# A change to a kernel

A Trainium2 kernel in Tile. Each change is traced through the code before it is run; then its result is given, and at the end why.

## The inputs

From the reference program:

~~~python
D_MODEL = 1024
BATCH = 1
SEQ = 1024
DEPTH = 2
MEM_LEN = 256
HEAD_DIM = 64
N_MIX_HEADS = D_MODEL // HEAD_DIM
N_MEM_HEADS = 4
N_TOK_HEADS = N_MIX_HEADS - N_MEM_HEADS
TOK_WIDTH = N_TOK_HEADS * HEAD_DIM
MEM_WIDTH = N_MEM_HEADS * HEAD_DIM
MIX_WIDTH = TOK_WIDTH + MEM_WIDTH
Q_LORA = 384
KV_LORA = 256
QK_NOPE = 64
QK_ROPE = 32
V_DIM = HEAD_DIM
QK_DIM = QK_NOPE + QK_ROPE
ROPE_THETA = 10000.0
Q_BLOCK = 128
CONV_W = 4
LRU_C = 8.0
N_LRU_BLOCKS = N_TOK_HEADS
LRU_BLOCK = TOK_WIDTH // N_LRU_BLOCKS
ALPHA = (2.0 * DEPTH) ** 0.25
BETA = (8.0 * DEPTH) ** -0.25
NORM_EPS = 1e-6
N_MLA = (DEPTH + 1) // 2
N_LRU = DEPTH // 2
MLA_IN = Q_LORA + KV_LORA + QK_ROPE + MIX_WIDTH + MEM_WIDTH
LRU_IN = TOK_WIDTH + MIX_WIDTH + MEM_WIDTH
kernel_name = "hybrid_mla_rglru_memory_deepnorm"
~~~

The reference program's inputs, by name, type and shape:

~~~text
x: float32 [1, 1024, 1024]
mem: float32 [1, 256, 1024]
positions: int32 [1, 1024]
mla_w_in: float32 [1, 1024, 1952]
mla_q_norm: float32 [1, 384]
mla_w_uq: float32 [1, 384, 1152]
mla_kv_norm: float32 [1, 256]
mla_w_ukv: float32 [1, 256, 1536]
lru_w_in: float32 [1, 1024, 2048]
lru_conv_w: float32 [1, 4, 768]
lru_conv_b: float32 [1, 768]
lru_w_rgate: float32 [1, 12, 64, 64]
lru_b_rgate: float32 [1, 768]
lru_w_igate: float32 [1, 12, 64, 64]
lru_b_igate: float32 [1, 768]
lru_lambda: float32 [1, 768]
w_mem_kv: float32 [2, 1024, 512]
w_out: float32 [2, 1024, 1024]
ln_g: float32 [2, 1024]
ln_b: float32 [2, 1024]
~~~

## The kernel

This version passes the check below. Parts that the changes do not touch are left out, as marked.

~~~python
import math
from contextlib import ExitStack
import numpy as np
import concourse.bass as bass
import concourse.tile as tile
from concourse import mybir
from concourse._compat import with_exitstack
F32 = mybir.dt.float32
F32R = mybir.dt.float32r
I32 = mybir.dt.int32
BF16 = mybir.dt.bfloat16
AF = mybir.ActivationFunctionType
ALU = mybir.AluOpType
AX = mybir.AxisListType
PSUM = bass.MemoryType.PSUM
DRAM = bass.MemoryType.DRAM
S = 1024
ALPHA = (2.0 * 2) ** 0.25
EPS = 1e-6
MAGIC = 12582912.0
INV_FREQ = [
    '0x1.0000000000000p+0', '0x1.1feb340000000p-1', '0x1.43d1360000000p-2', '0x1.6c310e0000000p-3',
# ... lines 23 to 26 left out
def _twopi_parts():
    rest, parts = 2.0 * math.pi, []
    for _ in range(4):
        e = math.floor(math.log2(rest))
        q = 2.0 ** (e - 11)
        p = math.floor(rest / q) * q
        parts.append(p)
        rest -= p
    return parts
@with_exitstack
def hybrid_kernel(ctx: ExitStack, tc: tile.TileContext, io):
    nc = tc.nc
    PE, ACT, DVE, POOL, SP = nc.tensor, nc.scalar, nc.vector, nc.gpsimd, nc.sync
    stop = io.get("stop", 99)
    main = ctx.enter_context(tc.tile_pool(name="main", bufs=1))
    small = ctx.enter_context(tc.tile_pool(name="small", bufs=2))
    psum = ctx.enter_context(tc.tile_pool(name="psum", bufs=1, space=PSUM))
    dram = ctx.enter_context(tc.tile_pool(name="dram", bufs=1, space=DRAM))
    def open_pool(name, side="left"):
        p = tc.tile_pool(name=name, bufs=1, reuse_waits="tile", side=side)
        return p, p.__enter__()
    def close_pool(h):
        h[0].__exit__(None, None, None)
    ident = main.tile([128, 128], F32, name="ident")
    cmask = main.tile([128, 128], BF16, name="cmask")
    vecs = main.tile([128, 53], F32, name="vecs")
    R16 = main.tile([128, S], F32R, name="R16")
    R17 = main.tile([128, S], F32R, name="R17")
    GA = [main.tile([128, S], F32, name=f"GA{i}") for i in range(4)]
    Pf = [main.tile([128, 512], F32, name=f"Pf{i}") for i in range(4)]
    Of = [main.tile([128, S], F32, name=f"Of{i}") for i in range(2)]
    wf = [main.tile([128, S], F32, name=f"wf{i}") for i in range(2)]
    bank = [psum.tile([128, 512], F32, name=f"bank{i}") for i in range(8)]
    pr = open_pool("pr", "right")
    R = [pr[1].tile([128, S], F32R, name=f"R{i}") for i in range(12)]
    ph = [pr[1].tile([128, 512], F32R, name=f"ph{i}") for i in range(4)]
    pl = [pr[1].tile([128, 512], F32R, name=f"pl{i}") for i in range(4)]
    POOL.memset(ident, 0.0)
    POOL.affine_select(out=ident, in_=ident, pattern=[[-1, 128]], compare_op=ALU.not_equal,
                       fill=1.0, base=0, channel_multiplier=1)
    POOL.memset(cmask, 0.0)
    POOL.affine_select(out=cmask, in_=cmask, pattern=[[-1, 128]], compare_op=ALU.is_ge,
                       fill=-1e30, base=0, channel_multiplier=1)
    cmaskT = main.tile([128, 128], BF16, name="cmaskT")
    POOL.memset(cmaskT, 0.0)
    POOL.affine_select(out=cmaskT, in_=cmaskT, pattern=[[1, 128]], compare_op=ALU.is_ge,
                       fill=-1e30, base=0, channel_multiplier=-1)
    def f32(ap):
        return ap.bitcast(F32)
    def hi_copy(eng, out, in_):
        if eng is POOL:
            POOL.tensor_scalar(out=out, in0=in_, scalar1=1.0, scalar2=0.0, op0=ALU.mult, op1=ALU.add)
        elif eng is ACT:
            ACT.copy(out, in_)
        else:
            DVE.tensor_copy(out, in_)
    def split(src, hi, lo, eng):
        hi_copy(eng, hi, src)
        DVE.tensor_tensor(out=lo, in0=src, in1=f32(hi), op=ALU.subtract)
    wjob = [0]
    ring = {"hi": [R[10], R16], "lo": [R[11], R17]}
    def load_w(ap, n, eng=POOL):
        j = wjob[0]
        wjob[0] += 1
        st = wf[j % 2][:, :n]
        SP.dma_start(st, ap)
        nb = len(ring["hi"])
        hi, lo = ring["hi"][j % nb], ring["lo"][j % nb]
        split(st, hi[:, :n], lo[:, :n], eng)
        return hi, lo
    def mm3(out, parts):
        n = len(parts)
        for i, (lh, ll, rh, rl) in enumerate(parts):
            PE.matmul(out, lh, rh, start=(i == 0), stop=False)
            PE.matmul(out, lh, rl, start=False, stop=False)
            PE.matmul(out, ll, rh, start=False, stop=(i == n - 1))
    def rsqrt(v, n):
        i1 = small.tile([128, n], I32, tag=f"rq_i{n}", name="rq_i")
        y = small.tile([128, n], I32, tag=f"rq_y{n}", name="rq_y")
        t = small.tile([128, n], F32, tag=f"rq_t{n}", name="rq_t")
        DVE.tensor_scalar(out=i1, in0=v.bitcast(I32), scalar1=1, scalar2=None, op0=ALU.arith_shift_right)
        DVE.tensor_scalar(out=y, in0=i1, scalar1=-1, scalar2=0x5F3759DF, op0=ALU.mult, op1=ALU.add)
        y = y.bitcast(F32)
        for _ in range(4):
            DVE.tensor_tensor(out=t, in0=y, in1=y, op=ALU.mult)
            DVE.scalar_tensor_tensor(out=t, in0=t, scalar=-0.5, in1=v, op0=ALU.mult, op1=ALU.mult)
            DVE.scalar_tensor_tensor(out=y, in0=t, scalar=1.5, in1=y, op0=ALU.add, op1=ALU.mult)
        return y
    pa = open_pool("pa")
    xh = [pa[1].tile([128, S], F32R, name=f"xh{k}") for k in range(8)]
    xl = [pa[1].tile([128, S], F32R, name=f"xl{k}") for k in range(8)]
    G = GA + [pa[1].tile([128, S], F32, name=f"GP{i}") for i in range(4)]
    wc_slots = [(R[i][:, 0:384], R[i][:, 384:672]) for i in range(10)]
    wc_slots += [(t[:, 0:384], t[:, 384:672]) for t in (R16, R17)]
    wc_slots += [(t[0][:, 0:384], t[1][:, 0:288]) for t in (ph[0:2], ph[2:4], pl[0:2], pl[2:4])]
    wch, wcl = wc_slots[0::2], wc_slots[1::2]
    wstage = wf + Of + [pa[1].tile([128, 672], F32, name=f"ws{i}") for i in range(2)]
    def c_mm(s, k, ps):
        sl = slice(s * 128, (s + 1) * 128)
        for j, w in enumerate((384, 288)):
            out = ps[j][:, :w]
            PE.matmul(out, xh[k][:, sl], wch[k][j], start=(k == 0), stop=False)
            PE.matmul(out, xh[k][:, sl], wcl[k][j], start=False, stop=False)
            PE.matmul(out, xl[k][:, sl], wch[k][j], start=False, stop=(k == 7))
    def pair(i):
        return bank[2 * (i % 4)], bank[2 * (i % 4) + 1]
    krn = pa[1].tile([128, 8, 32], F32, name="krn")
    posi = pa[1].tile([128, 8], I32, name="posi")
    invf = pa[1].tile([128, 16], F32, name="invf")
    for k in range(8):
        if k == 0:
            for q in range(2):
                SP.dma_start(G[k][:, q * 512:(q + 1) * 512], io["xT"][k * 128:(k + 1) * 128, q * 512:(q + 1) * 512])
                if q == 0:
                    SP.dma_start(wstage[0][:, :672], io["wc"][0])
        else:
            SP.dma_start(G[k], io["xT"][k * 128:(k + 1) * 128, :])
            SP.dma_start(wstage[k % 6][:, :672], io["wc"][k])
        if k == 1:
            SP.dma_start(posi, io["posT"])
            SP.dma_start(invf, io["invf"])
            SP.dma_start(vecs, io["vecs"])
        st = wstage[k % 6][:, :672]
        if k == 0:
            for q in range(2):
                cs = slice(q * 512, (q + 1) * 512)
                split(G[k][:, cs], xh[k][:, cs], xl[k][:, cs], ACT)
                if q == 0:
                    for j, a, b in ((0, 0, 384), (1, 384, 672)):
                        split(st[:, a:b], wch[k][j], wcl[k][j], POOL)
        else:
            split(G[k], xh[k], xl[k], ACT)
            for j, a, b in ((0, 0, 384), (1, 384, 672)):
                split(st[:, a:b], wch[k][j], wcl[k][j], POOL)
        for s in range(3):
            c_mm(s, k, pair(s))
    def c_finish(s, ps):
        g = G[s]
        ACT.copy(g[:, 0:384], ps[0][:, 0:384])
        ACT.copy(g[:, 384:640], ps[1][:, 0:256])
        DVE.tensor_copy(krn[:, s, :], ps[1][:, 256:288])
        sq = small.tile([128, 2], F32, tag="sq", name="sq")
        for j, (a, b) in enumerate(((0, 384), (384, 640))):
            ACT.activation(g[:, 640:640 + b - a], g[:, a:b], AF.Square, accum_out=sq[:, j:j + 1])
        v = small.tile([128, 2], F32, tag="rms_v", name="rms_v")
        for j, n in enumerate((384, 256)):
            DVE.tensor_scalar(out=v[:, j:j + 1], in0=sq[:, j:j + 1], scalar1=1.0 / n, scalar2=EPS,
                              op0=ALU.mult, op1=ALU.add)
        y = rsqrt(v, 2)
        for j, (a, b) in enumerate(((0, 384), (384, 640))):
            DVE.tensor_scalar(out=g[:, a:b], in0=g[:, a:b], scalar1=y[:, j:j + 1], scalar2=None, op0=ALU.mult)
    for s in range(3):
        c_finish(s, pair(s))
    for s in range(3, 8):
        for k in range(8):
            c_mm(s, k, pair(s))
        c_finish(s, pair(s))
    def proj_T(ps, hi, lo, mh, ml, nk):
        for n in range(2):
            mm3(ps[n], [(hi[:, k * 128:(k + 1) * 128], lo[:, k * 128:(k + 1) * 128], mh(n)[k], ml(n)[k])
                        for k in range(nk)])
    qmem_d = [dram.tile([2, 2, 128, S], F32, name=f"qmem_d{i}") for i in range(2)]
    gate_d = dram.tile([4, 128, S], F32, name="gate_d")
    y_d = dram.tile([8, 128, S], F32, name="y_d")
    qr_d = dram.tile([3, 2, 128, S], F32, name="qr_d")
    psi = [3]
    def next_ps():
        psi[0] += 1
        return pair(psi[0])
    HALF = [slice(0, 512), slice(512, 1024)]
    def qmem_proj(layer, m, ap, mh, ml, thi, tlo):
        hi, lo = load_w(ap, S)
        ps = next_ps()
        proj_T(ps, hi, lo, mh, ml, 8)
        for n, cs in enumerate(HALF):
            ACT.copy(thi[n], ps[n])
            DVE.tensor_tensor(out=tlo[n], in0=ps[n], in1=f32(thi[n]), op=ALU.subtract)
            SP.dma_start(qmem_d[layer][m, 0][:, cs], f32(thi[n]))
            SP.dma_start(qmem_d[layer][m, 1][:, cs], f32(tlo[n]))
    for m in range(2):
        qmem_proj(0, m, io["w0"][8 + m], lambda n: [x[:, HALF[n]] for x in xh], lambda n: [x[:, HALF[n]] for x in xl],
                  ph[2 * m:2 * m + 2], pl[2 * m:2 * m + 2])
    ang = pa[1].tile([128, 8, 16], F32, name="ang")
    kk = pa[1].tile([128, 8, 16], F32, name="kk")
    kh = pa[1].tile([128, 8, 16], F32, name="kh")
    sn = pa[1].tile([128, 8, 16], F32, name="sn")
    cs_ = pa[1].tile([128, 8, 16], F32, name="cs")
    posf = pa[1].tile([128, 8], F32, name="posf")
    DVE.tensor_copy(posf, posi)
    DVE.tensor_copy(ang, posf.unsqueeze(2).broadcast_to([128, 8, 16]))
    DVE.tensor_tensor(out=ang, in0=ang, in1=invf.unsqueeze(1).broadcast_to([128, 8, 16]), op=ALU.mult)
    DVE.tensor_scalar(out=kk, in0=ang, scalar1=1.0 / (2.0 * math.pi), scalar2=MAGIC, op0=ALU.mult, op1=ALU.add)
    DVE.tensor_scalar(out=kk, in0=kk, scalar1=MAGIC, scalar2=None, op0=ALU.subtract)
    DVE.tensor_scalar(out=kh, in0=kk, scalar1=MAGIC * 2048.0, scalar2=MAGIC * 2048.0, op0=ALU.add, op1=ALU.subtract)
    DVE.tensor_tensor(out=kk, in0=kk, in1=kh, op=ALU.subtract)
    for c in _twopi_parts():
        DVE.scalar_tensor_tensor(out=ang, in0=kh, scalar=-c, in1=ang, op0=ALU.mult, op1=ALU.add)
        DVE.scalar_tensor_tensor(out=ang, in0=kk, scalar=-c, in1=ang, op0=ALU.mult, op1=ALU.add)
    DVE.tensor_scalar(out=ang, in0=ang, scalar1=3.1415925, scalar2=-3.1415925, op0=ALU.min, op1=ALU.max)
    ACT.activation(sn, ang, AF.Sin)
    DVE.scalar_tensor_tensor(out=ang, in0=ang, scalar=-1.0, in1=ang, op0=ALU.mult, op1=ALU.max)
    DVE.tensor_scalar(out=ang, in0=ang, scalar1=-1.0, scalar2=math.pi / 2, op0=ALU.mult, op1=ALU.add)
    ACT.activation(cs_, ang, AF.Sin)
    kro = pa[1].tile([128, 8, 32], F32, name="kro")
    krt = pa[1].tile([128, 8, 16], F32, name="krt")
    t1, t2 = krn[:, :, 0:16], krn[:, :, 16:32]
    DVE.tensor_tensor(out=kro[:, :, 0:16], in0=t1, in1=cs_, op=ALU.mult)
    DVE.tensor_tensor(out=krt, in0=t2, in1=sn, op=ALU.mult)
    DVE.tensor_tensor(out=kro[:, :, 0:16], in0=kro[:, :, 0:16], in1=krt, op=ALU.subtract)
    DVE.tensor_tensor(out=kro[:, :, 16:32], in0=t1, in1=sn, op=ALU.mult)
    DVE.tensor_tensor(out=krt, in0=t2, in1=cs_, op=ALU.mult)
    DVE.tensor_tensor(out=kro[:, :, 16:32], in0=kro[:, :, 16:32], in1=krt, op=ALU.add)
    cT = [(R[2 * i], R[2 * i + 1]) for i in range(5)]
    for f in range(5):
        ps = next_ps()
        hi, lo = cT[f]
        g = vecs[:, f:f + 1]
        for n, cs in enumerate(HALF):
            for s in range(4):
                PE.transpose(ps[n][:, s * 128:(s + 1) * 128], G[n * 4 + s][:, f * 128:(f + 1) * 128], ident)
            ACT.activation(hi[:, cs], ps[n], AF.Copy, scale=g)
            DVE.scalar_tensor_tensor(out=lo[:, cs], in0=ps[n], scalar=g, in1=f32(hi)[:, cs], op0=ALU.mult, op1=ALU.subtract)
    cq, ckv = cT[:3], cT[3:]
    ps = next_ps()
    krh, krl = ph[0:2], pl[0:2]
    for n in range(2):
        for s in range(4):
            PE.transpose(ps[n][0:32, s * 128:(s + 1) * 128], kro[:, n * 4 + s, :], ident)
        ACT.copy(krh[n][0:32, :], ps[n][0:32, :])
        DVE.tensor_tensor(out=krl[n][0:32, :], in0=ps[n][0:32, :], in1=f32(krh[n])[0:32, :], op=ALU.subtract)
    CT, ST = Of
    bc = lambda t: t.unsqueeze(2).broadcast_to([128, 4, 4, 16])
    sneg = krt
    DVE.tensor_scalar(out=sneg, in0=sn, scalar1=-1.0, scalar2=None, op0=ALU.mult)
    for i, (lo16, hi16, dst) in enumerate(((cs_, cs_, CT), (sneg, sn, ST))):
        ps = next_ps()
        for n, cs in enumerate(HALF):
            tb = Pf[2 * i + n]
            tv = tb.rearrange("p (s r h) -> p s r h", s=4, h=32)
            DVE.tensor_copy(tv[:, :, :, 0:16], bc(lo16[:, n * 4:n * 4 + 4]))
            DVE.tensor_copy(tv[:, :, :, 16:32], bc(hi16[:, n * 4:n * 4 + 4]))
            for s in range(4):
                PE.transpose(ps[n][:, s * 128:(s + 1) * 128], tb[:, s * 128:(s + 1) * 128], ident)
            ACT.copy(dst[:, cs], ps[n])
    for m in range(8):
        hi, lo = load_w(io["w0"][m], S)
        ps = next_ps()
        proj_T(ps, hi, lo, lambda n: [x[:, HALF[n]] for x in xh], lambda n: [x[:, HALF[n]] for x in xl], 8)
        for n, cs in enumerate(HALF):
            ACT.activation(G[m][:, cs], ps[n], AF.Silu)
        if m >= 4:
            SP.dma_start(gate_d[m - 4], G[m])
    close_pool(pa)
    pb = open_pool("pb")
    sets = [[pb[1].tile([128, S], F32R, name=f"st{i}_{j}") for j in range(4)] for i in range(4)]
    VH = [pb[1].tile([128, 1040], F32R, name=f"VH{i}") for i in range(3)]
    VL = [pb[1].tile([128, 1040], F32R, name=f"VL{i}") for i in range(3)]
    den = pb[1].tile([128, S], F32, name="den")
    den_d = dram.tile([16, 2, S], F32, name="den_d")
    for st in sets:
        for n, cs in enumerate(HALF):
            SP.dma_start(f32(st[0])[64:96, cs], f32(krh[n])[0:32, :])
            SP.dma_start(f32(st[1])[64:96, cs], f32(krl[n])[0:32, :])
        POOL.memset(f32(st[0])[96:97, :], 1.0)
    def vview(t):
        return t.rearrange("p (s e d) -> p s e d", s=8, e=2)
    for i in range(3):
        POOL.memset(f32(vview(VH[i]))[:, :, :, 64:65], 1.0)
        POOL.memset(f32(vview(VL[i]))[:, :, :, 64:65], 0.0)
    mbank = [bank[5], bank[6], bank[7]]
    mi = [0]
    def next_m():
        mi[0] += 1
        return mbank[mi[0] % 3]
    SHUF = [(i + 16) % 32 for i in range(32)]
    def c_T(t, idx):
        return [x[idx] for x in t]
    cqh, cql = c_T(cq, 0), c_T(cq, 1)
    ckh, ckl = c_T(ckv, 0), c_T(ckv, 1)
    def evac_pair(ps, p, which, cs):
        for e in range(2):
            st = sets[(2 * p + e) % 4]
            hi, lo = st[which], st[which + 1]
            src = ps[e * 64:(e + 1) * 64, :]
            ACT.copy(hi[0:64, cs], src)
            DVE.tensor_tensor(out=lo[0:64, cs], in0=src, in1=f32(hi)[0:64, cs], op=ALU.subtract)
    def rope_rows(p):
        for e in range(2):
            h = 2 * p + e
            r0 = (h % 4) * 32
            SP.dma_start(f32(sets[h % 4][2])[64:96, :], qr_d[h // 4, 0, r0:r0 + 32, :])
            SP.dma_start(f32(sets[h % 4][3])[64:96, :], qr_d[h // 4, 1, r0:r0 + 32, :])
    def qk_proj(p):
        hi, lo = load_w(io["wqk"][p], 640)
        for which, o, mh, ml, nk in ((0, 384, ckh, ckl, 2), (2, 0, cqh, cql, 3)):
            for n in range(2):
                cs = slice(n * 512, (n + 1) * 512)
                ps = next_m()
                mm3(ps, [(hi[:, o + k * 128:o + (k + 1) * 128], lo[:, o + k * 128:o + (k + 1) * 128],
                          mh[k][:, cs], ml[k][:, cs]) for k in range(nk)])
                evac_pair(ps, p, which, cs)
    def rope_proj(g):
        hi, lo = load_w(io["wqr"][g], 384)
        ps = pair(g % 2)
        proj_T(ps, hi, lo, lambda n: [x[:, HALF[n]] for x in cqh], lambda n: [x[:, HALF[n]] for x in cql], 3)
        for n, cs in enumerate(HALF):
            ta, tb = Pf[2 * n], Pf[2 * n + 1]
            DVE.tensor_tensor(out=ta, in0=ps[n], in1=CT[:, cs], op=ALU.mult)
            DVE.stream_shuffle(tb, ps[n], SHUF)
            POOL.tensor_tensor(out=tb, in0=tb, in1=ST[:, cs], op=ALU.mult)
            DVE.tensor_tensor(out=ta, in0=ta, in1=tb, op=ALU.add)
            i = 2 * (1 - g % 2) + n
            split(ta, ph[i], pl[i], ACT)
            SP.dma_start(qr_d[g, 0][:, cs], f32(ph[i]))
            SP.dma_start(qr_d[g, 1][:, cs], f32(pl[i]))
    def v_proj(g):
        hi, lo = load_w(io["wuv"][g], 512)
        for s2 in range(4):
            ps = next_m()
            for s1 in range(2):
                s = s2 * 2 + s1
                sl = slice(s * 128, (s + 1) * 128)
                mm3(ps[:, s1 * 256:(s1 + 1) * 256],
                    [(ckh[k][:, sl], ckl[k][:, sl], hi[:, k * 256:(k + 1) * 256], lo[:, k * 256:(k + 1) * 256])
                     for k in range(2)])
            mv = ps.rearrange("p (s e d) -> p s e d", s=2, e=4)
            for pp in range(2):
                b = (2 * g + pp) % 3
                oh = vview(VH[b])[:, s2 * 2:s2 * 2 + 2, :, 0:64]
                ol = vview(VL[b])[:, s2 * 2:s2 * 2 + 2, :, 0:64]
                src = mv[:, :, 2 * pp:2 * pp + 2, :]
                ACT.copy(oh, src)
                DVE.tensor_tensor(out=ol, in0=src, in1=f32(oh), op=ALU.subtract)
    def neg_max_row(mx, dst_row):
        nm = small.tile([128, 8], F32, tag="nm", name="nm")
        DVE.tensor_reduce(out=nm, in_=mx, axis=AX.X, op=ALU.max, negate=True)
        ps = next_m()
        PE.transpose(ps[0:8, 0:128], nm, ident)
        nmt = small.tile([8, 128], F32R, tag="nmt", name="nmt")
        DVE.tensor_copy(nmt, ps[0:8, 0:128])
        SP.dma_start(f32(dst_row).rearrange("o (a b) -> o a b", a=8), f32(nmt))
    def max_pass(h):
        kh_, kl_, qh_, ql_ = sets[h % 4]
        mx = small.tile([128, 8, 2], F32, tag="mx", name="mx")
        POOL.memset(mx, -3.0e38)
        for i in range(8):
            for a in range(0, (i + 1) * 128, 512):
                w = min(512, (i + 1) * 128 - a)
                out = next_m()[:, 0:w]
                PE.matmul(out, qh_[0:96, i * 128:(i + 1) * 128], kh_[0:96, a:a + w], start=True, stop=True)
                if a + w == (i + 1) * 128:
                    d = out[:, w - 128:w]
                    DVE.tensor_tensor(out=d, in0=d, in1=cmask, op=ALU.add)
                DVE.tensor_reduce(out=mx[:, i, a // 512:a // 512 + 1], in_=out, axis=AX.X, op=ALU.max)
        neg_max_row(mx, qh_[96:97, :])
    unit = [0]
    def attn_unit(scores, n, scale, blocks, pv, first, last, ops):
        u = unit[0]
        unit[0] += 1
        ps = bank[u % 3]
        pf, hi, lo = Pf[u % 4], ph[u % 4], pl[u % 4]
        scores(ps)
        if len(blocks) == 2:
            z = ps[:, 0:512].rearrange("p (a b) -> p a b", b=128)[:, 0:4:3, :]
            DVE.tensor_tensor(out=z, in0=z, in1=cmaskT.unsqueeze(1).broadcast_to([128, 2, 128]), op=ALU.add)
        elif blocks:
            DVE.tensor_tensor(out=ps[:, 0:128], in0=ps[:, 0:128], in1=cmaskT, op=ALU.add)
        ACT.activation(pf[:, :n], ps[:, :n], AF.Exp, scale=scale)
        hi_copy(POOL, hi[:, :n], pf[:, :n])
        DVE.tensor_tensor(out=lo[:, :n], in0=pf[:, :n], in1=f32(hi)[:, :n], op=ALU.subtract)
        np_ = len(pv)
        for i, (vh, vl, c0, w, q0) in enumerate(pv):
            out = ops[0:65, q0:q0 + w]
            PE.matmul(out, vh, hi[:, c0:c0 + w], start=(first and i == 0), stop=False)
            PE.matmul(out, vl, hi[:, c0:c0 + w], start=False, stop=False)
            PE.matmul(out, vh, lo[:, c0:c0 + w], start=False, stop=(last and i == np_ - 1))
    def finish_chunk(gt, e, c, ops):
        cs = slice(c * 512, (c + 1) * 512)
        y = gt[e * 64:(e + 1) * 64, cs]
        DVE.tensor_tensor(out=y, in0=ops[0:64, :], in1=y, op=ALU.mult)
        ACT.copy(den[32 * e:32 * e + 1, cs], ops[64:65, :])
    def finish_pair(gt, slot):
        rn = small.tile([128, 16], F32, tag="rn", name="rn")
        for e in range(2):
            SP.dma_start(rn[:, e * 8:(e + 1) * 8], den[32 * e:32 * e + 1, :].rearrange("o (a b) -> o a b", a=128))
        DVE.reciprocal(rn, rn)
        for e in range(2):
            SP.dma_start(den_d[slot, e].rearrange("(a b) -> a b", a=128), rn[:, e * 8:(e + 1) * 8])
        rec = Of[slot % 2]
        for e in range(2):
            SP.dma_start(rec[e * 64:(e + 1) * 64, :], den_d[slot, e:e + 1, :].broadcast_to([64, S]))
        POOL.tensor_tensor(out=gt, in0=gt, in1=rec, op=ALU.mult)
    SC = 1.0 / math.sqrt(96.0)
    def main_head(h):
        kh_, kl_, qh_, ql_ = sets[h % 4]
        p, e = h // 2, h % 2
        vh, vl = vview(VH[p % 3]), vview(VL[p % 3])
        gt = GA[p % 4]
        for c in range(2):
            ops = bank[3 + c]
            units = [([(j, 0, 512, 0)], 512, []) for j in range(4 * c)]
            j = 4 * c
            units.append(([(j, 0, 512, 0)], 512, [0]))
            units.append(([(j + 1, 0, 384, 128), (j + 3, 384, 128, 384)], 512, [0, 384]))
            units.append(([(j + 2, 0, 256, 256)], 256, [0]))
            for ui, (tl, n, blocks) in enumerate(units):
                def scores(ps):
                    for (j, c0, w, q0) in tl:
                        ks = slice(j * 128, (j + 1) * 128)
                        qs = slice(c * 512 + q0, c * 512 + q0 + w)
                        out = ps[:, c0:c0 + w]
                        PE.matmul(out, kh_[0:96, ks], ql_[0:96, qs], start=True, stop=False)
                        PE.matmul(out, kl_[0:96, ks], qh_[0:96, qs], start=False, stop=False)
                        PE.matmul(out, kh_[0:97, ks], qh_[0:97, qs], start=False, stop=True)
                attn_unit(scores, n, SC, blocks,
                          [(vh[:, j, e, :], vl[:, j, e, :], c0, w, q0) for (j, c0, w, q0) in tl],
                          ui == 0, ui == len(units) - 1, ops)
            finish_chunk(gt, e, c, ops)
        if e == 1:
            finish_pair(gt, p)
            SP.dma_start(y_d[p], gt)
            if p < 4:
                SP.dma_start(gt, gate_d[p])
    if stop < 2:
        close_pool(pb)
        return
    qk_proj(0)
    rope_proj(0)
    rope_rows(0)
    v_proj(0)
    max_pass(0)
    max_pass(1)
    rope_proj(1)
    rope_proj(2)
    mem_d = dram.tile([4, 128, S], F32, name="mem_d")
    def mem_kv():
        mTh = [R[k // 4][:, (k % 4) * 256:(k % 4 + 1) * 256] for k in range(8)]
        mTl = [R[2 + k // 4][:, (k % 4) * 256:(k % 4 + 1) * 256] for k in range(8)]
        for i in range(2):
            j = wjob[0]
            wjob[0] += 1
            SP.dma_start(wf[j % 2], io["memT"][i])
            split(wf[j % 2], R[i], R[2 + i], POOL)
        for layer in range(2):
            KH, KL = (R[4], R[5]) if layer == 0 else (R[8], R[9])
            VmH, VmL = (R[6], R[7]) if layer == 0 else (R[0], R[1])
            for m in range(2):
                hi, lo = load_w(io["wmk"][layer, m], S)
                if m == 0:
                    pk = next_m()
                out = pk[:, m * 256:(m + 1) * 256]
                mm3(out, [(hi[:, k * 128:(k + 1) * 128], lo[:, k * 128:(k + 1) * 128], mTh[k], mTl[k]) for k in range(8)])
            for e in range(2):
                src = pk[e * 64:(e + 1) * 64, 0:512].rearrange("p (m k) -> p m k", m=2)
                oh = KH[0:64, :].rearrange("p (m e k) -> p m e k", m=2, e=2)[:, :, e, :]
                ol = KL[0:64, :].rearrange("p (m e k) -> p m e k", m=2, e=2)[:, :, e, :]
                ACT.copy(oh, src)
                DVE.tensor_tensor(out=ol, in0=src, in1=f32(oh), op=ALU.subtract)
            POOL.memset(f32(KH)[64:65, :], 1.0)
            wv = [load_w(io["wmv"][layer, i], S) for i in range(2)]
            pv_ = next_m()
            for kt in range(2):
                parts = []
                for k in range(8):
                    hi, lo = wv[k // 4]
                    c = slice((k % 4) * 256, (k % 4 + 1) * 256)
                    parts.append((mTh[k][:, kt * 128:(kt + 1) * 128], mTl[k][:, kt * 128:(kt + 1) * 128], hi[:, c], lo[:, c]))
                mm3(pv_[:, kt * 256:(kt + 1) * 256], parts)
            src = pv_.rearrange("p (t h d) -> p t h d", t=2, h=4)
            oh = VmH[:, 0:520].rearrange("p (t h d) -> p t h d", t=2, h=4)
            ol = VmL[:, 0:520].rearrange("p (t h d) -> p t h d", t=2, h=4)
            ACT.copy(oh[:, :, :, 0:64], src)
            DVE.tensor_tensor(out=ol[:, :, :, 0:64], in0=src, in1=f32(oh)[:, :, :, 0:64], op=ALU.subtract)
            POOL.memset(f32(oh)[:, :, :, 64:65], 1.0)
            POOL.memset(f32(ol)[:, :, :, 64:65], 0.0)
            if layer == 1:
                SP.dma_start(mem_d[0, 0:65], f32(KH)[0:65, :])
                SP.dma_start(mem_d[1, 0:64], f32(KL)[0:64, :])
                SP.dma_start(mem_d[2, :, 0:520], f32(VmH)[:, 0:520])
                SP.dma_start(mem_d[3, :, 0:520], f32(VmL)[:, 0:520])
    def mem_max(layer, m, qh_, ql_, KH):
# ... lines 508 to 510 left out
        mx = small.tile([128, 8, 2], F32, tag="mx", name="mx")
        POOL.memset(mx, -3.0e38)
        for i4 in range(4):
            ps = next_m()
            for i2 in range(2):
                i = i4 * 2 + i2
                PE.matmul(ps[:, i2 * 256:(i2 + 1) * 256],
                          qh_[0:64, i * 128:(i + 1) * 128], KH[0:64, m * 256:(m + 1) * 256], start=True, stop=True)
            DVE.tensor_reduce(out=mx[:, i4 * 2:i4 * 2 + 2, 0:1], in_=ps.rearrange("p (a b) -> p a b", a=2),
                              axis=AX.X, op=ALU.max)
        neg_max_row(mx, qh_[64:65, :])
    def mem_main(m, qh_, ql_, KH, KL, VmH, VmL, slot, gts):
        vh = VmH[:, 0:520].rearrange("p (t h d) -> p t h d", t=2, h=4)
# ... lines 524 to 529 left out
                def scores(ps):
                    ks = slice(m * 256 + kt * 128, m * 256 + (kt + 1) * 128)
                    PE.matmul(ps, KH[0:64, ks], ql_[0:64, qs], start=True, stop=False)
                    PE.matmul(ps, KL[0:64, ks], qh_[0:64, qs], start=False, stop=False)
                    PE.matmul(ps, KH[0:65, ks], qh_[0:65, qs], start=False, stop=True)
# ... lines 535 to 537 left out
        if m % 2 == 1:
            finish_pair(gt, slot + m // 2)
            if slot == 6:
                SP.dma_start(y_d[6 + m // 2], gt)
    for h in range(12):
        p = h // 2 + 1
        if h % 2 == 0 and p < 6:
            rope_rows(p)
            qk_proj(p)
            if p % 2 == 0:
                v_proj(p // 2)
        if h == 10:
            mem_kv()
            for m in range(2):
                mem_max(0, m, sets[m][2], sets[m][3], R[4])
        if h % 2 == 1 and h < 10:
            max_pass(h + 1)
            max_pass(h + 2)
        main_head(h)
    if stop < 3:
        close_pool(pb)
        return
    for m in range(4):
        mem_main(m, sets[m % 2][2], sets[m % 2][3], R[4], R[5], R[6], R[7], 6, [GA[2], GA[3]])
        if m < 2:
            mem_max(0, m + 2, sets[m % 2][2], sets[m % 2][3], R[4])
    h_d = dram.tile([S, S], F32, name="h_d")
    def out_proj(layer, woh, wol, xres, ymm, lnt, gt, bt, after, group):
        SP.dma_start(gt, io["ln_g"][layer:layer + 1, :].broadcast_to([128, S]))
        SP.dma_start(bt, io["ln_b"][layer:layer + 1, :].broadcast_to([128, S]))
        for s0 in range(0, 8, group):
            for kh in range(2):
                for s in range(s0, s0 + group):
                    ps = pair(s)
                    ys = ymm(kh, s)
                    for n, ns in enumerate(HALF):
                        for k4, (hi, lo) in enumerate(ys):
                            k = kh * 4 + k4
                            PE.matmul(ps[n], hi, woh[k][:, ns], start=(k == 0), stop=False)
# ... lines 577 to 580 left out
    def out_ln(s, ps, xres, lnt, gt, bt, after):
        xr = lnt[s % len(lnt)]
        SP.dma_start(xr, xres[s * 128:(s + 1) * 128, :])
        st = small.tile([128, 2, 6], F32, tag="bn", name="bn")
        for n, cs in enumerate(HALF):
            DVE.scalar_tensor_tensor(out=xr[:, cs], in0=xr[:, cs], scalar=ALPHA, in1=ps[n], op0=ALU.mult, op1=ALU.add)
            DVE.bn_stats(st[:, n, :], xr[:, cs])
        mv = small.tile([128, 2], F32, tag="mv", name="mv")
        DVE.bn_aggr(mv, st)
        v = small.tile([128, 1], F32, tag="lnv", name="lnv")
        DVE.tensor_scalar(out=v, in0=mv[:, 1:2], scalar1=EPS, scalar2=None, op0=ALU.add)
        y = rsqrt(v, 1)
        DVE.scalar_tensor_tensor(out=xr, in0=xr, scalar=mv[:, 0:1], in1=gt, op0=ALU.subtract, op1=ALU.mult)
        DVE.scalar_tensor_tensor(out=xr, in0=xr, scalar=y[:, 0:1], in1=bt, op0=ALU.mult, op1=ALU.add)
        after(s, xr)
    def load_wout(layer, tiles):
        woh, wol = [], []
        for k in range(8):
            j = wjob[0]
            wjob[0] += 1
            hi, lo = tiles[2 * k][:, 0:S], tiles[2 * k + 1][:, 0:S]
            SP.dma_start(wf[j % 2], io["wout"][layer, k * 128:(k + 1) * 128, :])
            split(wf[j % 2], hi, lo, POOL)
            woh.append(hi)
            wol.append(lo)
        return woh, wol
    close_pool(pr)
    pht = open_pool("pht", "right")
    HTh = [pht[1].tile([128, 8, 512], F32R, name=f"HTh{i}") for i in range(2)]
    HTl = [pht[1].tile([128, 8, 512], F32R, name=f"HTl{i}") for i in range(2)]
    hth = lambda n: [HTh[n][:, k, :] for k in range(8)]
    htl = lambda n: [HTl[n][:, k, :] for k in range(8)]
    def after0(s, h):
        SP.dma_start(h_d[s * 128:(s + 1) * 128, :], h)
        ps = pair(s + 2)
        hs, sl = s // 4, slice((s % 4) * 128, (s % 4 + 1) * 128)
        for n in range(2):
            for k in range(4):
                PE.transpose(ps[n][:, k * 128:(k + 1) * 128], h[:, (n * 4 + k) * 128:(n * 4 + k + 1) * 128], ident)
            pv = ps[n].rearrange("p (k t) -> p k t", k=4)
            oh, ol = HTh[hs][:, n * 4:n * 4 + 4, sl], HTl[hs][:, n * 4:n * 4 + 4, sl]
            ACT.copy(oh, pv)
            DVE.tensor_tensor(out=ol, in0=pv, in1=f32(oh), op=ALU.subtract)
    wt = [sets[3][0], sets[3][1], sets[0][0], sets[0][1], sets[1][0], sets[1][1], VH[1], VL[1], VH[0], VL[0],
          sets[2][0], sets[2][1], sets[2][2], sets[2][3], VH[2], VL[2]]
    woh, wol = load_wout(0, wt)
    def ymm0(kh, s):
        i = 2 * s + kh
        t = Pf[i % 4].rearrange("p (k t) -> p k t", k=4)
        SP.dma_start(t, y_d[kh * 4:kh * 4 + 4, :, s * 128:(s + 1) * 128].rearrange("k p t -> p k t"))
        yt = (R16, R17)[i % 2].rearrange("p (a k t) -> p a k t", a=2, k=4)
        hi, lo = yt[:, 0], yt[:, 1]
        hi_copy(POOL, hi, t)
        DVE.tensor_tensor(out=lo, in0=t, in1=f32(hi), op=ALU.subtract)
        return [(hi[:, k, :], lo[:, k, :]) for k in range(4)]
    out_proj(0, woh, wol, io["x"], ymm0, GA, Of[0], Of[1], after0, 2)
    wjob[0] += wjob[0] % 2
    ring["hi"], ring["lo"] = [sets[1][2]], [sets[1][3]]
    hi0, lo0 = load_w(io["w1"][0], S)
    ps = next_ps()
    proj_T(ps, hi0, lo0, hth, htl, 8)
    u_ps = ps
    close_pool(pb)
    pc0 = open_pool("pc0")
    G1 = GA + [pc0[1].tile([128, S], F32, name=f"GB{i}") for i in range(4)]
    rg = [pc0[1].tile([128, S], F32R, name=f"rg{i}") for i in range(2)]
    ring["hi"], ring["lo"] = [R16, rg[0]], [R17, rg[1]]
    pc = open_pool("pc")
    U = [pc[1].tile([128, S + 4], F32, name=f"U{i}") for i in range(2)]
    XC = [pc[1].tile([128, S], F32, name=f"XC{i}") for i in range(2)]
    XH = [pc[1].tile([128, S], F32R, name=f"XH{i}") for i in range(2)]
    XL = [pc[1].tile([128, S], F32R, name=f"XL{i}") for i in range(2)]
    RR = [pc[1].tile([128, S], F32, name=f"RR{i}") for i in range(2)]
    II = [pc[1].tile([128, S], F32, name=f"II{i}") for i in range(2)]
    WGH = pc[1].tile([128, 1536], F32R, name="WGH")
    WGL = pc[1].tile([128, 1536], F32R, name="WGL")
    for i in range(2):
        j = wjob[0]
        wjob[0] += 1
        SP.dma_start(wf[j % 2][:, 0:768], io["wg"][i])
        split(wf[j % 2][:, 0:768], WGH[:, i * 768:(i + 1) * 768], WGL[:, i * 768:(i + 1) * 768], POOL)
    CW, CB, BR, BI, LAM = 5, 29, 35, 41, 47
    cf = main.tile([128, 6], F32, name="cf")
    sa = small.tile([128, 6], F32, tag="sp_a", name="sp_a", bufs=1)
    sb = small.tile([128, 6], F32, tag="sp_b", name="sp_b", bufs=1)
    sc = small.tile([128, 6], F32, tag="sp_c", name="sp_c", bufs=1)
    lam = vecs[:, LAM:LAM + 6]
    DVE.scalar_tensor_tensor(out=sa, in0=lam, scalar=-1.0, in1=lam, op0=ALU.mult, op1=ALU.min)
    ACT.activation(sa, sa, AF.Exp)
    DVE.tensor_scalar(out=sb, in0=sa, scalar1=2.0, scalar2=None, op0=ALU.add)
    DVE.reciprocal(sb, sb)
    DVE.tensor_tensor(out=sa, in0=sa, in1=sb, op=ALU.mult)
    DVE.tensor_tensor(out=sb, in0=sa, in1=sa, op=ALU.mult)
    DVE.memset(sc, 1.0 / 17.0)
    for d in (15, 13, 11, 9, 7, 5, 3, 1):
        DVE.tensor_tensor(out=sc, in0=sc, in1=sb, op=ALU.mult)
        DVE.tensor_scalar(out=sc, in0=sc, scalar1=1.0 / d, scalar2=None, op0=ALU.add)
    DVE.scalar_tensor_tensor(out=sc, in0=sc, scalar=2.0, in1=sa, op0=ALU.mult, op1=ALU.mult)
    DVE.tensor_scalar(out=sb, in0=lam, scalar1=-1.0, scalar2=0.0, op0=ALU.mult, op1=ALU.max)
    DVE.tensor_tensor(out=sc, in0=sc, in1=sb, op=ALU.add)
    DVE.tensor_scalar(out=cf, in0=sc, scalar1=-8.0, scalar2=None, op0=ALU.mult)
    for i in range(2):
        POOL.memset(U[i][:, 0:3], 0.0)
    def lru_conv(t, ps):
        b = t % 2
        up, xc = U[b], XC[b]
        for n in range(2):
            ACT.copy(up[:, 3 + n * 512:3 + (n + 1) * 512], ps[n])
        DVE.tensor_scalar(out=xc, in0=up[:, 0:S], scalar1=vecs[:, CW + 4 * t:CW + 4 * t + 1],
                          scalar2=vecs[:, CB + t:CB + t + 1], op0=ALU.mult, op1=ALU.add)
        for j in range(1, 4):
            DVE.scalar_tensor_tensor(out=xc, in0=up[:, j:j + S], scalar=vecs[:, CW + 4 * t + j:CW + 4 * t + j + 1],
                                     in1=xc, op0=ALU.mult, op1=ALU.add)
        split(xc, XH[b], XL[b], POOL)
    def lru_rest(t):
# ... lines 696 to 705 left out
        ACT.activation(a, rr, AF.Exp, scale=cf[:, t:t + 1])
        ACT.activation(rr, rr, AF.Tanh, scale=cf[:, t:t + 1])
        POOL.tensor_tensor(out=ii, in0=ii, in1=xc, op=ALU.mult)
        ACT.activation(xc, a, AF.Square)
        DVE.scalar_tensor_tensor(out=rr, in0=xc, scalar=1.0, in1=rr, op0=ALU.add, op1=ALU.mult)
        ACT.activation(rr, rr, AF.Sqrt, scale=-1.0)
        DVE.tensor_tensor(out=ii, in0=rr, in1=ii, op=ALU.mult)
        DVE.tensor_tensor_scan(out=G1[t], data0=a, data1=ii, initial=0.0, op0=ALU.mult, op1=ALU.add)
    lru_conv(0, u_ps)
    for t in range(1, 6):
        hi, lo = load_w(io["w1"][t], S)
        ps = next_ps()
# ... lines 718 to 726 left out
    qs_ = [[pd[1].tile([128, S], F32R, name=f"mq{i}_{j}") for j in range(2)] for i in range(3)]
    KH1 = pd[1].tile([128, S], F32R, name="KH1")
    KL1 = pd[1].tile([128, S], F32R, name="KL1")
    VH1 = pd[1].tile([128, 520], F32R, name="VH1")
    VL1 = pd[1].tile([128, 520], F32R, name="VL1")
    ph[:] = [pd[1].tile([128, 512], F32R, name=f"mph{i}") for i in range(4)]
    pl[:] = [pd[1].tile([128, 512], F32R, name=f"mpl{i}") for i in range(4)]
    den = pd[1].tile([128, S], F32, name="den1")
# ... lines 735 to 738 left out
    def gate1(m):
        hi, lo = load_w(io["w1"][6 + m], S)
        ps = (bank[6], bank[7])
        proj_T(ps, hi, lo, hth, htl, 8)
        for n, cs in enumerate(HALF):
            if m >= 6:
                ACT.activation(G1[m][:, cs], ps[n], AF.Silu)
            else:
                ACT.activation(ps[n], ps[n], AF.Silu)
                DVE.tensor_tensor(out=G1[m][:, cs], in0=ps[n], in1=G1[m][:, cs], op=ALU.mult)
# ... lines 749 to 760 left out
    wt1 = [pe[1].tile([128, S], F32R, name=f"wo1_{i}") for i in range(16)]
# ... lines 762 to 764 left out
    def after1(s, h):
        SP.dma_start(io["out"][s * 128:(s + 1) * 128, :], h)
    close_pool(pht)
    py = open_pool("py", "right")
    yh = [py[1].tile([128, S], F32R, name=f"yh{k}") for k in range(8)]
    yl = [py[1].tile([128, S], F32R, name=f"yl{k}") for k in range(8)]
    for k in range(8):
        split(G1[k], yh[k], yl[k], POOL if k % 2 else ACT)
    def ymm1(kh, s):
        sl = slice(s * 128, (s + 1) * 128)
        return [(yh[k][:, sl], yl[k][:, sl]) for k in range(kh * 4, kh * 4 + 4)]
# ... lines 776 to 782 left out
    def tiles(w, m0, nt):
        kk = w.shape[0] // 128
        t = w[:, m0:m0 + nt * 128].reshape(kk, 128, nt, 128)
        return c(t.transpose(2, 1, 0, 3).reshape(nt, 128, kk * 128))
# ... lines 787 to 792 left out
    wqr = tiles(uq[:, :, 64:].reshape(384, 384), 0, 3)
# ... lines 794 to 820 left out
def kernel(**inputs):
# ... lines 822 to 826 left out
    io = {}
    for name, a in arrays.items():
        io[name] = nc.dram_tensor(name, a.shape, mybir.dt.from_np(a.dtype), kind="ExternalInput").ap()
    io["out"] = nc.dram_tensor("out", (S, S), F32, kind="ExternalOutput").ap()
# ... lines 831 to 835 left out
~~~

## The check

Each version is built for the chip and then run in the instruction-level simulator with its race detector on. The run must end, and the outputs must be finite and agree with the reference within bounds. A version can fail by a data race, a semaphore race, a deadlock, NaN or inf, wrong values, a read of memory that it has not written, or a refusal by the build. The simulator fills memory that was never written with NaN and refuses most reads of bytes that still belong to an earlier tile. Tile gives a tile its slot at its first write; tiles of one tag take their slots in the order in which the code first writes them, while other ready work may be reordered; a deadlock over slots is found when the kernel is built. The race detector takes semaphore waits and drains, with what follows from them, as order. Queue order serves between TensorE's matmuls and transposes, except in the row-tile case below; on another engine it does not order a compute instruction's write after an earlier compute instruction's read, whatever the distance. It also counts as data races, when nothing orders them, two engines on one PSUM bank and 32-partition quadrant, reads included; two matmuls from different row tiles of one tiling mode into one bank and quadrant; and two Pool instructions in which different Q7 cores both read or both write the same 16 partitions, the cores being counted from each operand's start partition. A wait on an engine's compute instruction covers its earlier compute instructions. Most reads of SBUF or PSUM bytes last written under another tensor's name are refused, padding included.

## Change 1, to the kernel above

~~~diff
--- before.py
+++ after.py
@@ -48,7 +48,7 @@
     def close_pool(h):
         h[0].__exit__(None, None, None)
     ident = main.tile([128, 128], F32, name="ident")
-    cmask = main.tile([128, 128], BF16, name="cmask")
+    cmask = main.tile([128, 512], BF16, name="cmask")
     vecs = main.tile([128, 53], F32, name="vecs")
     R16 = main.tile([128, S], F32R, name="R16")
     R17 = main.tile([128, S], F32R, name="R17")
@@ -65,7 +65,7 @@
     POOL.affine_select(out=ident, in_=ident, pattern=[[-1, 128]], compare_op=ALU.not_equal,
                        fill=1.0, base=0, channel_multiplier=1)
     POOL.memset(cmask, 0.0)
-    POOL.affine_select(out=cmask, in_=cmask, pattern=[[-1, 128]], compare_op=ALU.is_ge,
+    POOL.affine_select(out=cmask[:, 384:512], in_=cmask[:, 384:512], pattern=[[-1, 128]], compare_op=ALU.is_ge,
                        fill=-1e30, base=0, channel_multiplier=1)
     cmaskT = main.tile([128, 128], BF16, name="cmaskT")
     POOL.memset(cmaskT, 0.0)
@@ -268,6 +268,25 @@
             for s in range(4):
                 PE.transpose(ps[n][:, s * 128:(s + 1) * 128], tb[:, s * 128:(s + 1) * 128], ident)
             ACT.copy(dst[:, cs], ps[n])
+    SHUF = [(i + 16) % 32 for i in range(32)]
+    def c_T(t, idx):
+        return [x[idx] for x in t]
+    cqh, cql = c_T(cq, 0), c_T(cq, 1)
+    ckh, ckl = c_T(ckv, 0), c_T(ckv, 1)
+    def rope_proj(g):
+        hi, lo = load_w(io["wqr"][g], 384)
+        ps = pair(g % 2)
+        proj_T(ps, hi, lo, lambda n: [x[:, HALF[n]] for x in cqh], lambda n: [x[:, HALF[n]] for x in cql], 3)
+        for n, cs in enumerate(HALF):
+            ta, tb = Pf[2 * n], Pf[2 * n + 1]
+            DVE.tensor_tensor(out=ta, in0=ps[n], in1=CT[:, cs], op=ALU.mult)
+            DVE.stream_shuffle(tb, ps[n], SHUF)
+            POOL.tensor_tensor(out=tb, in0=tb, in1=ST[:, cs], op=ALU.mult)
+            DVE.tensor_tensor(out=ta, in0=ta, in1=tb, op=ALU.add)
+            i = 2 * (1 - g % 2) + n
+            split(ta, ph[i], pl[i], ACT)
+            SP.dma_start(qr_d[g, 0][:, cs], f32(ph[i]))
+            SP.dma_start(qr_d[g, 1][:, cs], f32(pl[i]))
     for m in range(8):
         hi, lo = load_w(io["w0"][m], S)
         ps = next_ps()
@@ -276,6 +295,8 @@
             ACT.activation(G[m][:, cs], ps[n], AF.Silu)
         if m >= 4:
             SP.dma_start(gate_d[m - 4], G[m])
+        if 1 <= m <= 3:
+            rope_proj(m - 1)
     close_pool(pa)
     pb = open_pool("pb")
     sets = [[pb[1].tile([128, S], F32R, name=f"st{i}_{j}") for j in range(4)] for i in range(4)]
@@ -298,11 +319,6 @@
     def next_m():
         mi[0] += 1
         return mbank[mi[0] % 3]
-    SHUF = [(i + 16) % 32 for i in range(32)]
-    def c_T(t, idx):
-        return [x[idx] for x in t]
-    cqh, cql = c_T(cq, 0), c_T(cq, 1)
-    ckh, ckl = c_T(ckv, 0), c_T(ckv, 1)
     def evac_pair(ps, p, which, cs):
         for e in range(2):
             st = sets[(2 * p + e) % 4]
@@ -325,20 +341,6 @@
                 mm3(ps, [(hi[:, o + k * 128:o + (k + 1) * 128], lo[:, o + k * 128:o + (k + 1) * 128],
                           mh[k][:, cs], ml[k][:, cs]) for k in range(nk)])
                 evac_pair(ps, p, which, cs)
-    def rope_proj(g):
-        hi, lo = load_w(io["wqr"][g], 384)
-        ps = pair(g % 2)
-        proj_T(ps, hi, lo, lambda n: [x[:, HALF[n]] for x in cqh], lambda n: [x[:, HALF[n]] for x in cql], 3)
-        for n, cs in enumerate(HALF):
-            ta, tb = Pf[2 * n], Pf[2 * n + 1]
-            DVE.tensor_tensor(out=ta, in0=ps[n], in1=CT[:, cs], op=ALU.mult)
-            DVE.stream_shuffle(tb, ps[n], SHUF)
-            POOL.tensor_tensor(out=tb, in0=tb, in1=ST[:, cs], op=ALU.mult)
-            DVE.tensor_tensor(out=ta, in0=ta, in1=tb, op=ALU.add)
-            i = 2 * (1 - g % 2) + n
-            split(ta, ph[i], pl[i], ACT)
-            SP.dma_start(qr_d[g, 0][:, cs], f32(ph[i]))
-            SP.dma_start(qr_d[g, 1][:, cs], f32(pl[i]))
     def v_proj(g):
         hi, lo = load_w(io["wuv"][g], 512)
         for s2 in range(4):
@@ -375,9 +377,10 @@
                 out = next_m()[:, 0:w]
                 PE.matmul(out, qh_[0:96, i * 128:(i + 1) * 128], kh_[0:96, a:a + w], start=True, stop=True)
                 if a + w == (i + 1) * 128:
-                    d = out[:, w - 128:w]
-                    DVE.tensor_tensor(out=d, in0=d, in1=cmask, op=ALU.add)
-                DVE.tensor_reduce(out=mx[:, i, a // 512:a // 512 + 1], in_=out, axis=AX.X, op=ALU.max)
+                    DVE.tensor_tensor_reduce(out=out, in0=out, in1=cmask[:, 512 - w:512], scale=1.0, scalar=-3.0e38,
+                                             op0=ALU.add, op1=ALU.max, accum_out=mx[:, i, a // 512:a // 512 + 1])
+                else:
+                    DVE.tensor_reduce(out=mx[:, i, a // 512:a // 512 + 1], in_=out, axis=AX.X, op=ALU.max)
         neg_max_row(mx, qh_[96:97, :])
     unit = [0]
     def attn_unit(scores, n, scale, blocks, pv, first, last, ops):
@@ -392,8 +395,9 @@
         elif blocks:
             DVE.tensor_tensor(out=ps[:, 0:128], in0=ps[:, 0:128], in1=cmaskT, op=ALU.add)
         ACT.activation(pf[:, :n], ps[:, :n], AF.Exp, scale=scale)
-        hi_copy(POOL, hi[:, :n], pf[:, :n])
-        DVE.tensor_tensor(out=lo[:, :n], in0=pf[:, :n], in1=f32(hi)[:, :n], op=ALU.subtract)
+        hi_eng, lo_eng = (ACT, POOL) if u % 3 == 0 else (POOL, DVE)
+        hi_copy(hi_eng, hi[:, :n], pf[:, :n])
+        lo_eng.tensor_tensor(out=lo[:, :n], in0=pf[:, :n], in1=f32(hi)[:, :n], op=ALU.subtract)
         np_ = len(pv)
         for i, (vh, vl, c0, w, q0) in enumerate(pv):
             out = ops[0:65, q0:q0 + w]
@@ -450,14 +454,10 @@
     if stop < 2:
         close_pool(pb)
         return
+    rope_rows(0)
     qk_proj(0)
-    rope_proj(0)
-    rope_rows(0)
+    max_pass(0)
     v_proj(0)
-    max_pass(0)
-    max_pass(1)
-    rope_proj(1)
-    rope_proj(2)
     mem_d = dram.tile([4, 128, S], F32, name="mem_d")
     def mem_kv():
         mTh = [R[k // 4][:, (k % 4) * 256:(k % 4 + 1) * 256] for k in range(8)]
@@ -541,6 +541,9 @@
                 SP.dma_start(y_d[6 + m // 2], gt)
     for h in range(12):
         p = h // 2 + 1
+        if h == 0:
+            main_head(0)
+            max_pass(1)
         if h % 2 == 0 and p < 6:
             rope_rows(p)
             qk_proj(p)
@@ -553,7 +556,8 @@
         if h % 2 == 1 and h < 10:
             max_pass(h + 1)
             max_pass(h + 2)
-        main_head(h)
+        if h > 0:
+            main_head(h)
     if stop < 3:
         close_pool(pb)
         return
~~~

### Trace

1. The diff, hunk by hunk:
 - `cmask` goes from [128, 128] to [128, 512] BF16 in pool `main`.
 - Its `affine_select` now covers columns 384:512 only.
 - `SHUF`, `c_T`, `cqh`/`cql`, `ckh`/`ckl` and `rope_proj` move ahead of the gate loop, while `pa` is open. `rope_proj(m - 1)` runs after gate tiles m = 1, 2, 3 and touches Pf0-3, ph/pl, banks 0-3, the `load_w` ring and `qr_d`.
 - The old copies of these definitions are removed.
 - `max_pass` gets a fused `tensor_tensor_reduce` on the diagonal chunk, with banks 5-7, `cmask` and `mx`.
 - `attn_unit` picks ACT/POOL or POOL/DVE by `u % 3`.
 - The start becomes `rope_rows(0)`, `qk_proj(0)`, `max_pass(0)`, `v_proj(0)`.
 - `main_head(0)` and `max_pass(1)` go to the top of the trip h = 0, and the later `main_head(h)` is skipped for h = 0.

2. Is all of the wider `cmask` written before it is read? `POOL.memset(cmask, 0.0)` names the whole tile, so columns 0:384 are zero. The select keeps 0 where p - j >= 0 and fills -1e30 elsewhere, now on the last 128 columns. The bytes are written under the right name.

3. Does the widening fit? The growth is 1024 - 256 = 768 bytes per partition, and the pools are nearly full, so the total is formed with each tile padded to 32 bytes.
 - `main`: ident 512, cmask 1024, vecs 212 padded to 224, R16 and R17 8192, GA 16384, Pf 8192, Of 8192, wf 8192, cmaskT 256, cf 24 padded to 32. Sum 51200.
 - `small`, two buffers a tag: six rq tags 384, sq and rms_v 128, nm 64, nmt 1024, mx 128, rn 128, bn 128, mv 64, lnv 64, and three sp tags with one buffer 96. Sum 2208.
 - `pr`: 12 x 4096 + 8 x 2048 = 65536.
 - `pa`: 16 x 4096 + 4 x 4096 + 2 x 2688 + krn 1024 + posi 32 + invf 64 + five of 512 + posf 32 + kro 1024 + krt 512 = 92544.
 - `pb`: 16 x 4096 + 6 x 4160 + den 4096 = 65536 + 24960 + 4096 = 94592.

4. The limit: the Trainium skill's SBUF page gives 224 KiB active less 16 KiB of descriptor scratch, about 208 KiB, which is 212992 bytes.
 - With `pa`: 51200 + 2208 + 65536 + 92544 = 211488, which leaves 1504.
 - With `pb`: 51200 + 2208 + 65536 + 94592 = 213536, which is 544 over.
 - Before the change the same sum was 212768, or 224 under, so the count agrees with a kernel that builds.

5. Could any of that sum be dropped? `main` and `small` stay open throughout. `pr` closes only at `close_pool(pr)`, after all the heads, and `pht`, which follows while `pb` is still open, is also 4 x 16384 = 65536. Leaving out cf and the sp tags, which are written after `pb` closes, saves 128 and still leaves 213408. Without any padding the sum would be about 212948 and would just fit. The excess therefore rests on the 32-byte rounding and on the limit being exactly 208 KiB.

6. What does the early `rope_proj` overwrite? Its line is `i = 2 * (1 - g % 2) + n`. For g = 0, i is 2, 3; for g = 1, i is 0, 1; for g = 2, i is 2, 3 again. The rotated key rows live in `krh, krl = ph[0:2], pl[0:2]`. Their readers are `SP.dma_start(f32(st[0])[64:96, cs], f32(krh[n])[0:32, :])` and its `krl` twin, after `close_pool(pa)`. In the old order `rope_proj(1)` came after those DMAs. Now it runs at m = 2, so `split(ta, ph[i], pl[i], ACT)` replaces ph[0], ph[1], pl[0], pl[1] first.

7. Does anything keep a copy of the key rows? No printed line does. Tile orders the accesses as written, so there is no race: rows 64:96 of every key tile receive the rotated query rows of head 4. Scores of all 12 heads become finite and wrong. If the kernel builds, this is certain on every schedule.

8. The other inputs of `rope_proj`: CT and ST are Of[0] and Of[1], written by `ACT.copy(dst[:, cs], ps[n])` before the loop. cqh and cql sit in R0-R5, and the ring uses R10, R11, R16, R17, so nothing collides. Pf0-3 were last read by the table transposes. `qr_d` is written before `rope_rows` reads it.

9. The fused reduction: for i = 0, w = 128 and the mask is 384:512. For i = 4, the chunk a = 0 takes the plain reduce and a = 512 has w = 128. For i = 7, the second chunk has w = 512 and the mask is 0:512. The last 128 columns always meet the triangle. One input is in PSUM and one in SBUF, and the output is a 4-byte dtype. The Trainium skill does not say how this builder treats `tensor_tensor_reduce`.

10. `attn_unit`: on `u % 3 == 0` ACT writes hi and POOL writes lo from pf and hi, all in SBUF, so POOL meets no PSUM. All operands start at partition 0, so each Q7 core keeps its own partitions.

11. Order of heads: `main_head(0)` needs row 96 of sets[0][2] from `max_pass(0)`, and VH[0]/VL[0] from `v_proj(0)`; both precede it. `rope_rows(1)` and `qk_proj(1)` write sets 2 and 3, which head 0 does not read. `max_pass(1)` precedes `main_head(1)`. This place is sound.

12. Ranking: two faults stand. The space sum exceeds the limit by 544 bytes and would be met while building, before any value is computed. The lost key rows are certain but show only in a run. The forecast is a refusal for space, with wrong values as the outcome should the allocator have slightly more room than this count.

Verdict before the run: the build refuses it (chance of passing: 3 in 100).

### Result

The version was refused by the build.

~~~text
ValueError: Not enough space for pool "pb" with 92.375 kb per partition, max_allocated=0 in MemoryType.SB. There was 91.6875 kb per partition left
  Pool allocated at kernel.py:47
  line 836, in kernel: hybrid_kernel(tc, io)
~~~

## Trying a fix

Steps 3-5 found it: `pb` asks 92.375 KiB (94592 bytes), 91.6875 (93888) remain, so 704 are missing, not 544. Moving `cmask` into `Of[1]`, free of `ST` after the early `rope_proj`, keeps the fusion. Step 6's key rows need `ph[0:2]`, `pl[0:2]` left alone.

~~~diff
--- before.py
+++ after.py
@@ -49,5 +49,4 @@
         h[0].__exit__(None, None, None)
     ident = main.tile([128, 128], F32, name="ident")
-    cmask = main.tile([128, 512], BF16, name="cmask")
     vecs = main.tile([128, 53], F32, name="vecs")
     R16 = main.tile([128, S], F32R, name="R16")
@@ -65,7 +64,4 @@
     POOL.affine_select(out=ident, in_=ident, pattern=[[-1, 128]], compare_op=ALU.not_equal,
                        fill=1.0, base=0, channel_multiplier=1)
-    POOL.memset(cmask, 0.0)
-    POOL.affine_select(out=cmask[:, 384:512], in_=cmask[:, 384:512], pattern=[[-1, 128]], compare_op=ALU.is_ge,
-                       fill=-1e30, base=0, channel_multiplier=1)
     cmaskT = main.tile([128, 128], BF16, name="cmaskT")
     POOL.memset(cmaskT, 0.0)
@@ -284,5 +280,5 @@
             POOL.tensor_tensor(out=tb, in0=tb, in1=ST[:, cs], op=ALU.mult)
             DVE.tensor_tensor(out=ta, in0=ta, in1=tb, op=ALU.add)
-            i = 2 * (1 - g % 2) + n
+            i = 2 + n
             split(ta, ph[i], pl[i], ACT)
             SP.dma_start(qr_d[g, 0][:, cs], f32(ph[i]))
@@ -298,4 +294,8 @@
         if 1 <= m <= 3:
             rope_proj(m - 1)
+    cmask = Of[1][:, 0:512]
+    POOL.memset(cmask, 0.0)
+    POOL.affine_select(out=cmask[:, 384:512], in_=cmask[:, 384:512], pattern=[[-1, 128]], compare_op=ALU.is_ge,
+                       fill=-1e30, base=0, channel_multiplier=1)
     close_pool(pa)
     pb = open_pool("pb")
@@ -417,5 +417,5 @@
         for e in range(2):
             SP.dma_start(den_d[slot, e].rearrange("(a b) -> a b", a=128), rn[:, e * 8:(e + 1) * 8])
-        rec = Of[slot % 2]
+        rec = Of[0]
         for e in range(2):
             SP.dma_start(rec[e * 64:(e + 1) * 64, :], den_d[slot, e:e + 1, :].broadcast_to([64, S]))
~~~

Dropping the 1024-byte tile leaves 94912 bytes for the 94592 of `pb`, 320 spare. `rec` stays in `Of[0]`, so the mask lasts until the final `max_pass`; `out_proj` reloads `Of[1]` later. With `i = 2 + n` the key rows survive until their DMAs. The remaining risks are the fused reduction, not yet run in the simulator, and likely any left-out use of `Of`. The patch should pass. Chance of passing: 77 in 100.

The patched version passed the check.

The run confirms that `pb` now fits and, for the outputs, that the patched version agrees with the reference; it was not run on a chip. The patch cures the space fault by freeing the bytes. It gives up the second `rec` buffer and the alternation of `ph`/`pl` halves in `rope_proj`. No run tested `i = 2 + n` alone. Whether a left-out line uses `Of` is not shown; the run met no fault from one.

## Why change 1 failed

The deciding rule comes from the message: a whole pool must fit in what the open pools leave. Before the change `cmask` took 768 bytes less, and `pb` fitted with 64 to spare.

The second fault has its own rule: Tile keeps conflicting accesses to the same bytes in program order, so the bytes that hold a value may be rewritten only below that value's last reader in the code. The key rows were safe while `rope_proj(1)` stood after the DMAs into `sets`.

On a chip. The build refuses this version, so no program exists and nothing reaches a chip.

The trace in hindsight. Steps 3 to 5 decided it, and the step 3 total for `pb` is exact. In step 4, "544 over", which step 12 repeats, is 704, "224 under" is 64, and "leaves 1504" becomes 1344 by the same shift; 160 bytes are missing from its count or too many in its limit of 212992, and the printed lines do not show which. In step 5, "rests on the 32-byte rounding" is not borne out: the padding is worth 588, less than the shortfall.

Steps 6 and 7, the overwritten `krh`/`krl`, hold by the code but were never run with the fault in place, since the build refused first. The patched version lacks that fault. Its run also settles step 9's doubt: the build accepts `tensor_tensor_reduce`, and the outputs agree.

To carry over. When a change widens or adds a tile in a pool that stays open, add the bytes of every pool open at once, at each later pool opening, and treat a margin of a few hundred bytes as uncertain, since lines not counted or the assumed limit can shift it.
